# A change to a kernel

A Trainium2 kernel in raw Bass. Each change is traced through the code before it is run; then its result is given, and at the end why.

## The inputs

From the reference program:

~~~python
D_MODEL = 1024
BATCH = 1
SEQ = 256
DEPTH = 2
MEM_LEN = 256
HEAD_DIM = 64
DIFF_HEADS = 4
DIFF_QK = 32
DIFF_V = 2 * DIFF_QK
MLA_HEADS = 4
MLA_Q_RANK = 256
MLA_KV_RANK = 128
MLA_NOPE = 64
MLA_ROPE = 32
MLA_V = 64
SWA_Q_HEADS = 8
SWA_KV_HEADS = 2
SWA_GROUP = SWA_Q_HEADS // SWA_KV_HEADS
SWA_WINDOW = 128
D_MIX = DIFF_HEADS * DIFF_V + MLA_HEADS * MLA_V + SWA_Q_HEADS * HEAD_DIM
IN_SIZES = [DIFF_HEADS * 2 * DIFF_QK, DIFF_HEADS * 2 * DIFF_QK, DIFF_HEADS * DIFF_V,
            MLA_Q_RANK, MLA_KV_RANK, MLA_ROPE,
            SWA_Q_HEADS * HEAD_DIM, SWA_KV_HEADS * HEAD_DIM, SWA_KV_HEADS * HEAD_DIM]
D_IN = sum(IN_SIZES)
IN_SPLITS = [int(v) for v in np.cumsum(IN_SIZES)[:-1]]
X_HEADS = 4
X_HEAD_DIM = D_MODEL // X_HEADS
D_FF = -(-8 * D_MODEL // (3 * 256)) * 256
N_ALIBI = DIFF_HEADS + SWA_Q_HEADS
QBLK = 128
ROPE_THETA = 10000.0
EPS = 1e-6
CTX_LEN = 256
GRID_W = 64
N_HEADS = 16
HEAD_DIM_2 = D_MODEL // N_HEADS
D_FF_2 = 2816
N_MIXERS = 2
def setup_inputs(seed=0):
    out = dict(first_inputs(seed))
    for name, value in second_inputs(seed + 1).items():
        if name != "x":
            out[name + "_2"] = value
    return out
def setup_inputs(seed=0):
    import zlib
    import numpy as np
    out = dict(_drawn_inputs(seed))
    spreads = {}
    factors = {'g_mix_post': 2.783,
     'diff_head_g': 3.191,
     'mla_q_norm_g': 8.0,
     'mla_kv_norm_g': 8.0,
     'g_x_pre': 3.321,
     'g_x_post': 3.268,
     'g_ffn_pre': 3.0,
     'g_ffn_post': 4.174,
     'ctx_2': 200.0,
     'ada_b_2': 3.881,
     'na_rpb_2': 64.0,
     'c_ctx_2': 8.0}
    for name, (base, spread) in spreads.items():
        noise = np.random.default_rng([zlib.crc32(name.encode()), seed]).standard_normal(out[name].shape)
        drawn = base * np.exp(spread * noise) if base else spread * noise
        out[name] = jnp.asarray(drawn.astype(out[name].dtype))
    for name, factor in factors.items():
        out[name] = (out[name] * factor).astype(out[name].dtype)
    return out
~~~

## The kernel

This version passes the check below. Parts that the changes do not touch are left out, as marked.

~~~python
import math
from contextlib import ExitStack, contextmanager
import numpy as np
import concourse.bass as bass
from concourse import mybir
ALU = mybir.AluOpType
ACT = mybir.ActivationFunctionType
F32 = mybir.dt.float32
F32R = mybir.dt.float32r
I32 = mybir.dt.int32
AX = mybir.AxisListType.X
P = 128
D = 1024
SEQ = 256
T = SEQ // P
KC = D // P
DEPTH = 2
GW = 512
UW = 1024
RING = 4
D_FF = 2816
FC = D_FF // P
FG = D_FF // 256
D_IN = 1952
IN_GW = D_IN // 4
# ... lines 26 to 32 left out
NA_H, NA_D, GRID = 16, 64, 64
RPB_H, RPB_W = 15, 31
N_ALIBI = DIFF_H + SWA_H
SLOPES = [2.0 ** (-8.0 * (i + 1) / N_ALIBI) for i in range(N_ALIBI)]
ALPHA = (2.0 * DEPTH) ** 0.25
# ... lines 38 to 44 stand in the diff
G_LN, B_LN = 94, 94 + 48
LAM_INIT = [0.8 - 0.6 * math.exp(-0.3 * l) for l in range(DEPTH)]
# ... lines 47 to 49 left out
START_LOADS = 9
R_X, R_Y, R_MEM = 8, 10, 30
R_SQ = (2, 6)
FOLDED = [(0, 0, 1, 3), (0, 0, 0, 3), (0, 1, 0, 6), (0, 2, 2, 0), (1, 0, 2, 3), (1, 1, 2, 6)]
TURN, OUT = 4, 6
# ... lines 55 to 57 left out
HALF_FIRST = 3
# ... lines 59 to 62 left out
ROOT = (C0, C1, C2)
# ... lines 64 to 95 left out
class Known:
    def __init__(self, eng, sems):
        self.eng, self.sems = eng, sems
# ... lines 99 to 101 left out
    def at(self, s, value):
        assert value > 0, (s, value)
        if self.turn is None:
            return value
        assert s in self.steps, s
        return self.turn * self.steps[s] + value
    def next(self, s, k=1):
        self.n[s] += k
        return self.at(s, self.n[s])
# ... lines 111 to 114 left out
    def last(self):
# ... lines 116 to 118 left out
        before = dict(self.n)
# ... lines 120 to 128 left out
def spread(ap, n, at=1):
    dims = [tuple(x) for x in ap.ap]
    return bass.AP(ap.tensor, ap.offset, dims[:at] + [(0, n)] + dims[at:])
def build(nc, ins, out):
    ctx = ExitStack()
    with ctx:
# ... lines 135 to 140 left out
        io = sb("io", [P, T, D])
# ... lines 142 to 180 left out
        zin, o, prob, probT, qkT, wk_sw, q96, k96, v_ml = stage_tiles(
# ... lines 182 to 202 left out
        _, pos_i, pos_c, pos_ci, pos_r, inv16, ang, dl, band, csig, lam_t = stage_tiles(
# ... lines 204 to 206 left out
        ps = ctx.enter_context(nc.psum_tensor("ps", [P, 8, 512], F32))
        ada_m = nc.dram_tensor("ada_m", (DEPTH, 2, 9 * D), F32, kind="Internal").ap()
        rpb_w = nc.dram_tensor("rpb_w", (NA_H, GRID, 7, GRID), F32, kind="Internal").ap()
# ... lines 210 to 270 left out
        sems = {s: ctx.enter_context(nc.semaphore(s)) for s in sem_names}
# ... lines 272 to 327 left out
        MAPS = {"mixer": (mixer_maps, prob, probT), "cross": (cross_maps, prob_x, probT_x), "na": (na_maps, prob_n, probT_n)}
        PROBS = {"mixer": 2, "na": 3}
        TILES = {"x": x, "io": io, "z": z, "o": o, "o_x": o_x, "o_n": qkv}
        def forward(stages):
            def do(name, *args, **kw):
                if name in stages:
                    stages[name](*args, **kw)
# ... lines 335 to 338 left out
            for l in range(DEPTH):
# ... lines 340 to 347 left out
                do("products_y", f"w_out{l}", keys=True, ada_load=True, done=2)
# ... lines 349 to 354 left out
                do("products_q", f"w_xq{l}")
# ... lines 356 to 362 stand in the diff
                do("load_rows", [("g_ffn_post", l)])
                do("ffn_in", f"w_ffn_in{l}", rms=True, ada=True)
# ... lines 365 to 371 stand in the diff
            do("ffn_out", "ffn_w_out_200", ada=ADA_OUTS, then=dict(src="x", mod=(0, 0)))
            do("ln", "io", 0.5, FC)
            for i in range(DEPTH):
                do("ffn_in", f"ffn_w_in_2{i}0", ada=i == 0, aside=i == 0)
                ln_rows(i, 0, 2, 0)
                do("ffn_out", f"ffn_w_out_2{i}0", ada=ADA_OUTS if i == 0 else (), then=dict(src="z", folded=0) if i == 0 else None)
                do("ln", "x", 0.5, FC, folded=None if i == 0 else 4)
                if i == 0:
                    do("na_tables")
                    do("products", "na_w_kv", 4, GW, "kv_n", then=dict(src="z", folded=1), aside=True)
# ... lines 382 to 413 left out
                tile = {"zin": zin, "q_x": tok_x, "qkv": qkv, "bch": bch}[dst]
# ... lines 415 to 424 left out
        def _(sp):
            my = Known(sp, sems)
            group = [0]
            stored = [0]
            asked = []
            made = [0]
            n_kv = [0]
            def renewed(*_, **kw):
                made[0] += 1
            def start():
                for dst, src in ((x[:, :, :], ins["x"][0].rearrange("(t p) d -> p t d", p=P)),
                                 (ident[:, :], ins["ident"]), (cols[:, :], ins["cols"])):
                    sp.dma_start(dst, src).then_inc(sems["start_x"], 16)
                sp.wait_ge(sems["zeroed"], my.next("zeroed"))
            def ada_unit(g, j, at=None):
                if g > 0:
                    sp.wait_ge(sems["ada_steps"], my.at("ada_steps", my.n["ada_steps"] + (2 * j + 2) * ada_vectors(g - 1)))
                src = ins["ada_w_2"][g * 4 + j] if at is None else ins["ada_w_2"][bass.ds(at * 4 + (g * 4 + j), 1), :, :].rearrange("o p w -> p (o w)")
                sp.dma_start(ada_land[:, j, :], src).then_inc(*my.up(f"ada_in{j}", 16))
# ... lines 444 to 448 left out
            def ada_store(at=None):
                g = stored[0]
                stored[0] += 1
                layer, columns = ada_columns_of(g, at)
                sp.wait_ge(sems["ada_sum"], my.next("ada_sum"))
                sp.dma_start(ada_m[layer, :, columns], ada_o[:, :]).then_inc(*my.up("ada_stored", 16))
            def ada_bias(g, at=None):
                layer, columns = ada_columns_of(g, at)
                for who in range(ada_vectors(g)):
                    sp.dma_start(ada_b[who:who + 1, :], ins["ada_b_2"][layer:layer + 1, columns]).then_inc(*my.up("ada_bias_in", 16))
# ... lines 459 to 466 left out
            def stream(w, first, count, extra=None, rolled=True):
                src = ins[w]
                width = src.shape[2]
                extra = extra or {}
                def unit(at):
# ... lines 472 to 474 left out
                    if u - RING + 1 > 0:
                        sp.wait_ge(sems["lo_ready"], my.at("lo_ready", u - RING + 1))
                    sp.dma_start(land[:, slot, 0:width], at).then_inc(*my.up(f"landed{slot}", 16))
# ... lines 478 to 498 left out
            def ada_extra(starts):
                extra = {}
                for start in starts:
                    g = group[0]
                    group[0] += 1
                    for j in range(4):
                        extra.setdefault(start + j, []).append(lambda g=g, j=j: ada_begin(g, j))
                    extra.setdefault(start + 4, []).append(lambda g=g: ada_finish(g))
                return {at: (lambda steps=steps: [step() for step in steps]) for at, steps in extra.items()}
            def products(w, groups, width, dst, then=None, aside=False):
# ... lines 509 to 521 stand in the diff
            def ffn_in(w, rms=False, ada=False, aside=False):
                if not ada:
# ... lines 524 to 526 left out
                src, u0, g0 = ins[w], my.n["units"], group[0]
                times = (FG - 1) // 2
                both = ada_vectors(g0)
                assert ada_vectors(g0 + times - 1) == ada_vectors(g0 - 1) == both and stored[0] == g0 - 1
                with my.turns(times, units=8, lo_ready=8, ada_steps=KC * both, ada_sum=1, ada_stored=16, ada_bias_in=16 * both,
                              **{f"ada_in{j}": 16 for j in range(4)}, **{f"landed{s}": 32 for s in range(RING)}) as i:
                    for k in range(8):
                        u = my.n["units"]
                        my.n["units"] += 1
                        sp.wait_ge(sems["lo_ready"], my.at("lo_ready", u - RING + 1))
                        sp.dma_start(land[:, u % RING, :], src[bass.ds(i * 8 + (4 + k), 1), :, :].rearrange("o p w -> p (o w)")
                                     ).then_inc(*my.up(f"landed{u % RING}", 16))
                        if k < 4:
                            ada_begin(g0, k, i)
                    ada_finish(g0, i)
# ... lines 542 to 557 stand in the diff
                                        ada_m[layer, who].rearrange("(v p) -> v p", p=P)).then_inc(*my.up("mrow_in", 16))
            def load_bias(h):
                for r in range(4):
                    sp.dma_start(bias_n(h)[(r % 2) * GRID:(r % 2 + 1) * GRID, r // 2, :],
                                 rpb_w[h, :, 3 - r:7 - r, :].rearrange("c a b -> c (a b)")
                                 ).then_inc(sems[f"bias_in{h % NA_BIAS}"], 16)
            def load_tables():
                ada_store()
                sp.wait_ge(sems["ada_steps"], my.at("ada_steps", my.n["ada_steps"] + KC * ada_vectors(ADA_GROUPS * DEPTH - 1)))
                sp.wait_ge(sems["rpb_out"], 16 * 7)
                sp.dma_start(mask_n[:, :, :], ins["na_mask"]).then_inc(sems["na_in"], 16)
                sp.dma_start(ada_land[:, 1, T * SEQ:T * SEQ + 128], ins["na_rope"]).then_inc(sems["na_in"], 16)
# ... lines 570 to 573 left out
            def attend(which, l):
                before = my.n["max_ready"]
                my.n["max_ready"] += len(MAPS[which][0]())
                def biases():
                    for h in range(NA_BIAS, NA_H):
                        sp.wait_ge(sems["max_ready"], my.at("max_ready", before + 2 * T * ((h - NA_BIAS) // 2 + 1)))
# ... lines 580 to 582 left out
            def store_x():
                sp.wait_ge(sems["rpb_out"], my.at("rpb_out", 16 * 7))
                sp.wait_ge(sems["ada_stored"], my.at("ada_stored", my.n["ada_stored"]))
                sp.wait_ge(sems["x_new"], my.next("x_new", T * made[0]))
                sp.dma_start(out[0].rearrange("(t p) d -> p t d", p=P), x[:, :, :]).then_inc(*my.up("out_stored", 16))
                sp.wait_ge(sems["out_stored"], my.at("out_stored", 16))
# ... lines 589 to 595 left out
        def _(pool):
# ... lines 597 to 618 left out
            def step(ins_):
                ins_.then_inc(*my.up("normed_o"))
                pool.wait_ge(*my.last())
            def diff_norm(l):
                mean, guess, part, gain = (newton[:, j, 0:8] for j in range(4))
# ... lines 624 to 663 left out
        def _(act):
# ... lines 665 to 691 left out
            def start():
# ... lines 693 to 695 left out
                load(io[:, :, :], ins["mem"][0].rearrange("(t p) d -> p t d", p=P))
                load(pos_i[:, :], bass.AP(ins["positions"].tensor, 0, [(0, P), (1, SEQ)]))
                load(pos_ci[:, :], ins["pos_cols"])
                load(inv16[:, :], bass.AP(ins["inv16"].tensor, 0, [(0, P), (1, 16)]))
                load(dl[:, :, :, :].rearrange("p a b c -> p (a b c)"),
                     bass.AP(ins["diff_lambda"].tensor, 0, [(0, P), (1, DEPTH * 4 * DIFF_D)]))
                load(band[:, :, :], ins["band"])
                load(sinks[:, :, :].rearrange("p a b -> p (a b)"),
                     bass.AP(ins["swa_sinks"].tensor, 0, [(0, P), (1, DEPTH * SWA_H)]))
                load(ghead[:, :, :].rearrange("p a b -> p (a b)"),
# ... lines 706 to 712 stand in the diff
                act.wait_ge(sems["start_v"], my.next("start_v"))
                act.activation(lam[:, 4:8], lam[:, 0:4], ACT.Exp).then_inc(*my.up("start_act"))
                act.activation(cosb[:, :, :], ang[:, 2, :, :], ACT.Sin).then_inc(*my.up("start_act"))
                act.activation(sinb[:, :, :], ang[:, 1, :, :], ACT.Sin).then_inc(*my.up("start_act"))
            def products(w, groups, width, dst, then=None, aside=False):
                n["taken"] += groups
                if then is None:
# ... lines 720 to 736 left out
                split(1)
# ... lines 738 to 744 stand in the diff
                    act.wait_ge(sems["turned"], my.next("turned"))
                    for c in range(2):
                        k = 2 * kp + c
                        gain = G_MEM + 8 * l + k
# ... lines 749 to 754 stand in the diff
                act.wait_ge(sems["taken"], my.at("taken", n["taken"] - 1))
                for t in range(T):
                    act.activation(z[:, 0, 384 * t:384 * t + 256], zin[:, t, CQ:CQ + 256], ACT.Square,
                                          accum_out=stat[:, 16 + t:17 + t]).then_inc(*my.up("mla_sq"))
                    act.activation(z[:, 0, 384 * t + 256:384 * (t + 1)], zin[:, t, CKV:CKV + P], ACT.Square,
# ... lines 760 to 773 left out
            def products_q(w):
# ... lines 775 to 781 stand in the diff
                split(1)
                o_hi(3)
                n["split_lo"] += KC // 2
                if keys:
                    for kp in (0, 1):
                        copy_pair(keysT[:, 2 * kp:2 * kp + 2, :], kp)
                    split(1)
                    for kp in (2, 3):
                        copy_pair(keysT[:, 2 * kp:2 * kp + 2, :], kp)
                else:
                    split(3 - done)
# ... lines 793 to 797 left out
                    act.wait_ge(sems["taken"], my.at("taken", n["taken"]))
# ... lines 799 to 834 left out
            def mla_weights(l):
                act.dma_start(wq_up[:, :, :], ins["mla_w_q_up"][l].rearrange("(k p) n -> p k n", p=P)).then_inc(*my.up("mla_w_in", 16))
                act.dma_start(wkv_up[:, :], ins["mla_w_kv_up"][l]).then_inc(*my.up("mla_w_in", 16))
            def load_io(name):
                act.dma_start(io[:, :, :], ins[name][0].rearrange("(t p) d -> p t d", p=P)).then_inc(sems["io_in"], 16)
# ... lines 840 to 879 left out
            def ffn_out(w, ada=(), columns=None, then=None):
# ... lines 881 to 890 left out
            def rms(units, early=False, gain=None):
# ... lines 892 to 910 left out
                _, high = halves("x", gain)
# ... lines 912 to 916 left out
            def ln(src, res, units, early=False, folded=None):
                n["w_used"] += units
                n["y_ready"] += 1 if early else 2
                def variance(t):
                    act.wait_ge(sems["centred"], my.next("centred"))
                    act.activation(stat[:, 4 + t:5 + t], stat[:, 20 + t:21 + t], ACT.Copy, scale=-1.0 / D).then_inc(*my.up("shifted"))
                    act.wait_ge(*my.last())
                    act.activation(flat(keysT[:, 4 * t:4 * t + 4, :]), two_banks(2 * t), ACT.Square,
                                          bias=stat[:, 4 + t:5 + t], accum_out=stat[:, t:t + 1]).then_inc(*my.up("squares"))
                def normalise(t):
                    act.wait_ge(sems["rstd"], my.next("rstd"))
                    act.activation(stat[:, 12 + t:13 + t], stat[:, 4 + t:5 + t], ACT.Copy, scale=stat[:, 8 + t:9 + t]).then_inc(*my.up("shifted"))
                    act.wait_ge(*my.last())
# ... lines 930 to 1063 left out
        def _(dve):
# ... lines 1065 to 1067 left out
            def step(ins_):
                ins_.then_inc(*my.up("dve"))
                dve.wait_ge(*my.last())
            def rsqrt(dst, src, size, width, name="dve", count=1, room=None):
                m, part, half = ((newton if room is None else room)[:, j, 0:width] for j in range(3))
# ... lines 1073 to 1081 left out
                for turn in range(3):
                    step(dve.tensor_tensor(part, m, guess, ALU.mult))
                    step(dve.scalar_tensor_tensor(half, part, -0.5, guess, ALU.mult, ALU.mult))
                    last = turn == 2
# ... lines 1086 to 1090 left out
            def root(dst, squares, name):
                one, *two = squares
                mean, part, guess = ps[:, OUT + 1, 0:1], ps[:, OUT + 1, 1:2], newton[:, 3, 0:1]
# ... lines 1094 to 1098 left out
                for c in ROOT:
                    step(dve.tensor_scalar(part, mean, guess, guess, ALU.mult, ALU.mult))
                    last = c is ROOT[-1]
# ... lines 1102 to 1110 left out
                dve.tensor_copy(pick_r[:, :, :], pick[:, :, :]).then_inc(*my.up("taken", 2))
            def angles():
                dve.wait_ge(sems["start_in"], my.next("start_in", 16 * START_LOADS))
# ... lines 1114 to 1127 left out
            def distances():
                for t in range(T):
                    ins_ = dve.tensor_scalar(dist[:, t, :], pos_r[:, :], pos_c[:, t:t + 1], None, ALU.subtract)
                step(ins_)
                step(dve.scalar_tensor_tensor(dist[:, :, :], dist[:, :, :], -1.0, dist[:, :, :], ALU.mult, ALU.max))
                step(dve.tensor_tensor(dist_w[:, :, :], dist[:, :, :], band[:, :, :], ALU.add))
            def tables():
                dve.wait_ge(sems["squares"], my.next("squares", T))
                rsqrt(stat[:, R_MEM:R_MEM + T], stat[:, 28:28 + T], D, T)
                dve.wait_ge(sems["start_act"], my.next("start_act", 4))
                for l in range(DEPTH):
                    step(dve.tensor_tensor(lam[:, 8 + l:9 + l], lam[:, 5 + 2 * l:6 + 2 * l], lam[:, 4 + 2 * l:5 + 2 * l], ALU.subtract))
                    step(dve.tensor_scalar(lam[:, 8 + l:9 + l], lam[:, 8 + l:9 + l], LAM_INIT[l], None, ALU.subtract))
                step(dve.tensor_scalar(csig[:, :, :], csig[:, :, :], 1.0, None, ALU.add))
                step(dve.reciprocal(csig[:, :, :], csig[:, :, :]))
                step(dve.tensor_tensor(ccol[:, :, :], ccol[:, :, :], csig[:, :, :], ALU.mult))
            def rstd_x():
                dve.wait_ge(sems["squares"], my.next("squares", T))
                dve.wait_ge(*my.last())
# ... lines 1147 to 1201 left out
            def scaled_out(dst, g, width, b, rstd, name, by=2):
                dve.wait_ge(sems["w_used"], my.next("w_used", 4))
                to = product_columns(dst, g, width)
                for t in range(T):
                    ins_ = dve.tensor_scalar(to[:, t, :], ps[:, b + by * t, 0:width], stat[:, rstd + t:rstd + t + 1], None, ALU.mult)
                if dst == "zin" and g == 3:
                    at = WK - 3 * IN_GW
                    for t in range(T):
                        for half in range(2):
                            ins_ = dve.tensor_scalar(wk_sw[:, t, half * SWA_D:(half + 1) * SWA_D],
                                                     ps[:, b + by * t, at + (1 - half) * SWA_D:at + (2 - half) * SWA_D],
                                                     stat[:, rstd + t:rstd + t + 1], None, ALU.mult)
# ... lines 1214 to 1222 stand in the diff
                    for c in range(2):
                        k = 2 * kp + c
# ... lines 1225 to 1227 left out
                            m_hi[:, k, :].bitcast(F32), ALU.mult, ALU.subtract)
# ... lines 1229 to 1238 stand in the diff
            def rope_keys():
                dve.wait_ge(*my.last())
                at = KR - 2 * IN_GW
                for t in range(T):
# ... lines 1243 to 1245 left out
                    r = stat[:, R_X + t:R_X + t + 1]
# ... lines 1247 to 1251 left out
            def kv_out(g):
                scaled_out("kv_x", g, GW, KV_BANKS[g][0], R_MEM, "kv_taken", KV_BANKS[g][1] - KV_BANKS[g][0])
            def products_q(w):
                dve.wait_ge(*my.last())
                ada_sums()
# ... lines 1257 to 1266 stand in the diff
            def ffn_in(w, rms=False, ada=False, aside=False):
                if rms:
                    dve.wait_ge(*my.last())
                def gate(g, out=group_out):
                    dve.wait_ge(sems["silu_ready"], my.next("silu_ready"))
                    n["w_used"] += 4
                    for t in range(T):
                        got = out(g, t, 256, 512)
                        if rms:
                            ins_ = dve.scalar_tensor_tensor(hid[:, g % 2, t, :], got, stat[:, R_X + t:R_X + t + 1], sg[:, t, :],
# ... lines 1277 to 1281 left out
                if aside:
                    dve.wait_ge(*my.last())
                times = (FG - 1) // 2
                both = ada_vectors(ada_at[0])
                sums = dict(ada_steps=KC * both, ada_split=1, dve=1, ada_mm=1, ada_sum=1, ada_bias_in=16 * both, ada_stored=16,
                            **{f"ada_in{j}": 16 for j in range(4)}) if ada else {}
                with my.turns(times, silu_ready=2, w_used=8, taken=2, split_hi=2, split_lo=2, **sums) as i:
                    if ada:
                        ada_sums()
                    for g in (0, 1):
                        at = bass.ds(i * 4 + 2 * g, 2)
                        turned_lo(hid_lo[:, at, :], hid_hi[:, at, :], 0)
                        gate(g + 1)
                    if ada:
                        ada_rows_out()
# ... lines 1297 to 1311 stand in the diff
                dve.wait_ge(sems["rows_in"], my.next("rows_in", 16))
                def scale_y(t, half):
                    dve.wait_ge(sems["squares"], my.next("squares"))
                    b = bank(2 * t + half)
                    return dve.tensor_tensor(b, b, rows[:, 0, half * GW:(half + 1) * GW], ALU.mult)
                def new_x(t):
                    sq = R_SQ[t]
                    root(stat[:, R_Y + t:R_Y + t + 1], (stat[:, sq:sq + 1], stat[:, sq + 1:sq + 2]), "dve")
                    dve.wait_ge(*my.last())
# ... lines 1321 to 1393 left out
            def mixer_prep(l):
                dve.wait_ge(*my.last())
# ... lines 1396 to 1416 left out
            def attend(which, l):
                make, _, _ = MAPS[which]
# ... lines 1419 to 1494 left out
            def products_na():
                dve.wait_ge(sems["na_in"], my.next("na_in", 32))
                dve.wait_ge(*my.last())
# ... lines 1498 to 1509 left out
            def rope_out(b, to):
# ... lines 1511 to 1528 left out
                dve.wait_ge(*my.last())
            def conv():
                dve.wait_ge(*my.last())
# ... lines 1532 to 1535 left out
                def convolve(kp):
                    dve.wait_ge(sems["conv_u"], my.next("conv_u"))
                    dve.wait_ge(*my.last())
                    for c in range(2):
# ... lines 1540 to 1547 left out
                        if c == 0:
                            dve.wait_ge(*my.last())
# ... lines 1550 to 1557 left out
            def ada_sums():
                g = ada_at[0]
                both = ada_vectors(g)
                for k in range(KC):
                    if k % 2 == 0:
                        dve.wait_ge(sems[f"ada_in{k // 2}"], my.next(f"ada_in{k // 2}", 16))
                    w = ada_land[:, k // 2, (k % 2) * GW:(k % 2 + 1) * GW]
                    for who in range(both):
                        acc = ps[:, ADA_ACC + who, :]
                        c = ccol[:, k, who:who + 1]
                        if k == 0:
                            ins_ = dve.tensor_scalar(acc, w, c, None, ALU.mult)
                        else:
                            dve.wait_ge(sems["ada_steps"], my.at("ada_steps", n["ada_steps"] - both + 1))
                            ins_ = dve.scalar_tensor_tensor(acc, w, c, acc, ALU.mult, ALU.add)
                        ins_.then_inc(*my.up("ada_steps"))
                if g > 0:
                    dve.wait_ge(sems["ada_mm"], my.at("ada_mm", n["ada_mm"]))
                dve.wait_ge(*my.last())
                for who in range(both):
                    ins_ = dve.tensor_copy(ada_hi[:, who, :], ps[:, ADA_ACC + who, :])
                step(ins_)
                for who in range(both):
                    ins_ = dve.tensor_tensor(ada_lo[:, who, :], ps[:, ADA_ACC + who, :], ada_hi[:, who, :].bitcast(F32), ALU.subtract)
                ins_.then_inc(*my.up("ada_split"))
            def ada_rows_out():
                g = ada_at[0]
                ada_at[0] += 1
                dve.wait_ge(sems["ada_mm"], my.next("ada_mm"))
                dve.wait_ge(sems["ada_bias_in"], my.next("ada_bias_in", 16 * ada_vectors(g)))
                if g > 0:
                    dve.wait_ge(sems["ada_stored"], my.next("ada_stored", 16))
                dve.tensor_tensor(ada_o[:, :], ps[0:2, ADA_OUT, :], ada_b[:, :], ALU.add).then_inc(*my.up("ada_sum"))
            def ada_columns(part):
                dve.wait_ge(sems["turned_v"], my.next("turned_v"))
                of = (slice(0, 2), slice(2, 3))[part]
                step(dve.tensor_copy(mcol[:, of, :], bank(ADA_OUT, 3 * P).rearrange("p (a b) -> p a b", a=3)[:, of, 0:72]))
                for v in (1, 4, 7):
                    ins_ = dve.tensor_scalar(mcol[:, of, v * KC:(v + 1) * KC], mcol[:, of, v * KC:(v + 1) * KC], 1.0, None, ALU.add)
                ins_.then_inc(*my.up("mcol"))
                dve.wait_ge(*my.last())
            def ada_folds(part):
                for j, (layer, norm, m, v) in enumerate(FOLDED):
                    if m // 2 != part:
                        continue
                    scale, shift = mcol[:, m, (v + 1) * KC:(v + 2) * KC], mcol[:, m, v * KC:(v + 1) * KC]
                    at = (layer * 3 + norm) * KC
                    dve.tensor_tensor(fold[:, j, 0, :], cols[:, G_LN + at:G_LN + at + KC], scale, ALU.mult)
                    step(dve.tensor_tensor(fold[:, j, 1, :], cols[:, B_LN + at:B_LN + at + KC], scale, ALU.mult))
                    step(dve.tensor_tensor(fold[:, j, 1, :], fold[:, j, 1, :], shift, ALU.add))
# ... lines 1608 to 1614 left out
        def _(pe):
# ... lines 1616 to 1621 left out
            def start():
                pe.wait_ge(sems["start_x"], my.next("start_x", 16 * 3))
# ... lines 1624 to 1631 stand in the diff
                    pe.wait_ge(sems["o_taken"], my.at("o_taken", n["o_taken"]))
            def product(u, a, k, left_hi, left_lo, outs, width, first, last):
                slot = u % RING
                for t in (outs if isinstance(outs, dict) else range(T)):
                    lh, ll = left_hi[:, k, t * P:(t + 1) * P], left_lo[:, k, t * P:(t + 1) * P]
                    for dst, col in outs[t]:
                        wh = w_hi[:, slot, a * width + col:a * width + col + dst.shape[1]]
                        wl = w_lo[:, slot, a * width + col:a * width + col + dst.shape[1]]
                        pe.matmul(dst, lh, wh, start=first, stop=False)
# ... lines 1641 to 1646 left out
            def group(banks, width, new=False, after=None):
                for j in range(4):
                    if new:
                        pe.wait_ge(sems["split_lo"], my.at("split_lo", n["split_lo"] - 3 + j))
                    u = n["units"]
                    n["units"] += 1
                    pe.wait_ge(sems["lo_ready"], my.at("lo_ready", u + 1))
                    for a in range(2):
                        k = 2 * j + a
                        done = product(u, a, k, h_hi, h_lo, [[(bank(b, width), 0)] for b in banks], width, k == 0, k == KC - 1)
                    done.then_inc(*my.up("w_used"))
                    if after and j in after:
                        after[j]()
# ... lines 1660 to 1718 left out
                        pe.wait_ge(sems["taken"], my.at("taken", n["taken"] - 1))
# ... lines 1720 to 1723 left out
            def turn_mem(l):
                def ready(t):
                    if t == 0 and l == 0:
                        pe.wait_ge(sems["start_in"], 16 * START_LOADS)
                    elif t == 0:
                        pe.wait_ge(sems["io_in"], my.next("io_in", 16))
                pe.wait_ge(sems["taken"], my.at("taken", n["taken"] - 1))
                turn_free(out=True)
# ... lines 1732 to 1738 stand in the diff
                def keys(src, col, of):
                    if of[0] == 0:
# ... lines 1741 to 1750 left out
                        pe.wait_ge(sems["taken"], my.at("taken", n["taken"]))
# ... lines 1752 to 1756 left out
                    pe.wait_ge(sems["taken"], my.at("taken", n["taken"] - 1))
                    group((g % 2, g % 2 + 2), GW, after=turned_in(g))
                    n["taken"] += 1
            def products(w, groups, width, dst, then=None, aside=False):
# ... lines 1761 to 1763 left out
                if then:
                    for g in range(2, groups):
                        pe.wait_ge(sems["taken"], my.at("taken", n["taken"] - 1))
                        if g == groups - 1:
                            make_h(**then, now=True)
                            group_by_tile((1, 3), width)
                        else:
                            group((g % 2, g % 2 + 2), width)
# ... lines 1772 to 1774 left out
                with my.turns(groups // 2 - 1, units=8, lo_ready=8, w_used=8, taken=2):
                    for g in range(2):
# ... lines 1777 to 1787 stand in the diff
                    c0 = n["copied"]
                    if keys:
                        n["copied"] += KC // 2
                        turn_key("io", 0, 0, c0)
                        turn_key("io", 0, 1, c0)
                        after[0] = lambda: [turn_key("io", 0, kp, c0) for kp in (2, 3)]
                    for j in range(done + 1, 4):
                        out_unit(j)
                    n["split_lo"] += KC // 2
                if sums:
                    after[2] = ada_sum
                group_by_tile((1, 3), GW, after=after)
            def turn_hid(g):
                pe.wait_ge(sems["taken"], my.at("taken", n["taken"]))
# ... lines 1802 to 1808 left out
            def ffn_in(w, rms=False, ada=False, aside=False):
# ... lines 1810 to 1813 left out
                sums = dict(ada_split=1, ada_mm=1, ada_sum=1) if ada else {}
                with my.turns(times, units=8, lo_ready=8, w_used=8, taken=2, split_lo=2, turned=2, **sums):
                    for g in range(2):
                        pe.wait_ge(sems["taken"], my.at("taken", n["taken"] - 1))
# ... lines 1818 to 1823 left out
            def ffn_out(w, ada=(), columns=None, then=None):
                def part(u, k, outs):
                    return product(u, 0, k, hid_hi, hid_lo, {t: [(bank(2 * t + half), half * GW) for half in of] for t, of in outs.items()},
                                   UW, k == 0, k == FC - 1)
                first = HALF_FIRST
                pe.wait_ge(sems["taken"], my.at("taken", n["taken"] - 1))
                u = n["units"]
                n["units"] += first
                for k in range(first):
                    pe.wait_ge(sems["lo_ready"], my.at("lo_ready", u + k + 1))
                    part(u + k, k, {0: (1,), 1: (1,)})
                pe.wait_ge(sems["taken"], my.at("taken", n["taken"]))
                for k in range(first):
                    part(u + k, k, {0: (0,), 1: (0,)}).then_inc(*my.up("w_used"))
                turn_hid(FG - 1)
                for k in range(first, FC - 4):
                    u = n["units"]
                    n["units"] += 1
                    pe.wait_ge(sems["lo_ready"], my.at("lo_ready", u + 1))
# ... lines 1843 to 1851 stand in the diff
                n["units"] += 4
                for half in range(2):
                    for j in range(4):
                        if half == 0:
                            pe.wait_ge(sems["lo_ready"], my.at("lo_ready", u + j + 1))
                        done = part(u + j, FC - 4 + j, {0: (half,)})
                    done.then_inc(*my.up("y_ready"))
                for j in range(4):
                    part(u + j, FC - 4 + j, {1: (0, 1)}).then_inc(*my.up("w_used"))
# ... lines 1861 to 1932 left out
            def turn_key(src, col, kp, c0):
                tile = {"tok_x": tok_x, "qkv": qkv, "io": io}[src]
# ... lines 1935 to 1937 left out
            def turn_keys(src, col, dst):
                pe.wait_ge(sems["taken"], my.at("taken", n["taken"]))
                if dst is qT_n:
# ... lines 1941 to 1948 stand in the diff
                c0 = n["copied"]
# ... lines 1950 to 1953 left out
                def turn_latent(i):
                    col = (CQ, CQ + P, CKV)[i]
                    turn([[zin[:, t, col:col + P] for t in range(T)]], bank_free(i), "turned")
# ... lines 1957 to 1960 left out
                pe.wait_ge(sems["taken"], my.at("taken", n["taken"] - 1))
# ... lines 1962 to 1968 left out
                pe.wait_ge(sems["taken"], my.at("taken", n["taken"]))
# ... lines 1970 to 2037 left out
                    pe.wait_ge(sems["taken"], my.at("taken", n["taken"]))
# ... lines 2039 to 2053 left out
                    pe.wait_ge(sems["taken"], my.at("taken", n["taken"]))
                    pe.wait_ge(sems["copied"], my.at("copied", n["copied"] - 4))
                else:
                    pe.wait_ge(sems["taken"], my.at("taken", n["taken"] - 1))
# ... lines 2058 to 2066 left out
                            pe.wait_ge(sems["taken"], my.at("taken", n["taken"]))
# ... lines 2068 to 2089 left out
                            pe.wait_ge(sems["taken"], my.at("taken", n["taken"]))
# ... lines 2091 to 2106 left out
                pe.wait_ge(sems["taken"], my.at("taken", n["taken"]))
# ... lines 2108 to 2121 left out
            def ada_sum():
                g = ada_at[0]
                ada_at[0] += 1
                both = ada_vectors(g)
                pe.wait_ge(sems["ada_split"], my.next("ada_split"))
                if g > 0:
                    pe.wait_ge(sems["ada_sum"], my.at("ada_sum", n["ada_sum"]))
                for who in range(both):
                    pe.matmul(ps[0:2, ADA_OUT, :], pick_r[:, who, :], ada_hi[:, who, :], start=(who == 0), stop=False)
                    done = pe.matmul(ps[0:2, ADA_OUT, :], pick_r[:, who, :], ada_lo[:, who, :], start=False, stop=(who == both - 1))
                done.then_inc(*my.up("ada_mm"))
                n["ada_sum"] += 1
            def ada_columns(part):
                pe.wait_ge(sems["ada_sum"], my.at("ada_sum", n["ada_sum"]))
                of = ((0, 1), (2,))[part]
                pe.wait_ge(sems["mrow_in"], my.next("mrow_in", 16 * len(of)))
                for s in of:
                    done = pe.transpose(ps[:, ADA_OUT, s * P:s * P + 72], mrow[:, s, :], ident[0:72, 0:72])
                done.then_inc(*my.up("turned_v"))
                n["mcol"] += 1
# ... lines 2142 to 2151 left out
def columns(*vectors):
# ... lines 2153 to 2168 left out
def kernel(**inputs):
# ... lines 2170 to 2195 left out
    ins = {k: nc.dram_tensor(k + "_dram", a.shape, mybir.dt.from_np(a.dtype), kind="ExternalInput").ap()
# ... lines 2197 to 2201 left out
~~~

## The check

Each version is built for the chip and then run in the instruction-level simulator with its race detector on. The run must end, and the outputs must be finite and agree with the reference within bounds. A version can fail by a data race, a semaphore race, a deadlock, NaN or inf, wrong values, a read of memory that it has not written, or a refusal by the build. The simulator fills memory that was never written with NaN and refuses most reads of bytes that still belong to an earlier tile. The race detector takes semaphore waits and drains, with what follows from them, as order. Queue order serves between TensorE's matmuls and transposes, except in the row-tile case below; on another engine it does not order a compute instruction's write after an earlier compute instruction's read, whatever the distance. It also counts as data races, when nothing orders them, two engines on one PSUM bank and 32-partition quadrant, reads included; two matmuls from different row tiles of one tiling mode into one bank and quadrant; and two Pool instructions in which different Q7 cores both read or both write the same 16 partitions, the cores being counted from each operand's start partition. A wait on an engine's compute instruction covers its earlier compute instructions. Most reads of SBUF or PSUM bytes last written under another tensor's name are refused, padding included.

## Change 1, to the kernel above

~~~diff
--- before.py
+++ after.py
@@ -38,7 +38,7 @@
 ADA_SLOTS = 4
 ADA_GROUPS = 18
 ADA_BOTH = 10
-ADA_OUTS = (7, 12, 17)
+ADA_OUTS, ADA_OUTS_2, COLUMNS_AT = (7, 12, 17), (7, 13), 9
 FAR = 1e30
 G_MIX, G_X, G_MEM, G_FFN, G_MQ, G_MKV, G_CONV = 0, 16, 32, 48, 64, 68, 70
 N_COLS = 94 + 2 * 48
@@ -356,7 +356,7 @@
                 do("turn_keys", "tok_x", 0, qT_x)
                 do("attend", "cross", l)
                 do("turn_o", "o_x")
-                do("products_y", f"w_xo{l}", ada_load=True, sums=True)
+                do("products_y", f"w_xo{l}", ada_load=True, sums=1 + l)
                 do("rms", 8, early=True, gain=G_FFN + 8 * l)
                 do("square_x")
                 do("rstd_x")
@@ -365,7 +365,7 @@
                 if l == DEPTH - 1:
                     do("load_io", "ctx_2")
                 last = l == DEPTH - 1
-                do("ffn_out", f"w_ffn_out{l}", ada=ADA_OUTS, columns=0 if last else None, then=dict(src="io", mod=(1, 0)) if last else None)
+                do("ffn_out", f"w_ffn_out{l}", ada=ADA_OUTS if l == 0 else ADA_OUTS_2, columns=0 if last else None, then=dict(src="io", mod=(1, 0)) if last else None)
                 do("rms", FC, gain=None if last else G_MIX + 8 * (l + 1))
             do("ffn_in", "ffn_w_in_200", ada=True)
             ln_rows(0, 1, 2, 0)
@@ -509,13 +509,18 @@
                 first = 8 if w == "na_w_kv" else 0
                 stream("na_w_qkv" if w == "na_w_kv" else w, first, 4 * groups)
             def kv_weights(w):
+                if n_kv[0] == 0:
+                    for j in range(7):
+                        src = bass.AP(ins["na_rpb_2"].tensor, (4 + j) * RPB_W + 15,
+                                      [(RPB_H * RPB_W, NA_H), (-1, GRID), (1, GRID)])
+                        sp.dma_start(rpb_w[:, :, j, :], src).then_inc(sems["rpb_out"], 16)
                 stream(w, 0, KV_UNITS)
                 n_kv[0] = my.n["units"]
-            def products_y(w, keys=False, ada_load=False, sums=False, done=0):
+            def products_y(w, keys=False, ada_load=False, sums=0, done=0):
                 if not ada_load:
                     stream(w, 0, 8)
                     return
-                extra = ada_extra([3 if keys else 0])
+                extra = ada_extra([3] if keys else [0, 3][0:sums])
                 if keys:
                     extra[3] = lambda had=extra[3], u=n_kv[0]: (sp.wait_ge(sems["w_used"], my.at("w_used", u)), had())
                 stream(w, 0, 8, extra, rolled=False)
@@ -542,16 +547,12 @@
                 group[0] += times
                 stored[0] += times - 1
             def ffn_out(w, ada=(), columns=None, then=None):
-                extra = ada_extra([at - 5 for at in ada])
+                extra = ada_extra([at - 2 for at in ada])
                 if columns is not None:
-                    extra[FC - 10] = lambda had=extra.get(FC - 10), n=columns: (had and had(), ada_rows(n))
+                    extra[3] = lambda: stored[0] < group[0] and stored[0] < ADA_GROUPS and ada_store()
+                    extra[5] = lambda had=extra.get(5): (ada_rows(columns), had and had())
                 stream(w, 0, FC, extra, rolled=not extra)
             def ada_rows(part):
-                if part == 0:
-                    for j in range(7):
-                        src = bass.AP(ins["na_rpb_2"].tensor, (4 + j) * RPB_W + 15,
-                                      [(RPB_H * RPB_W, NA_H), (-1, GRID), (1, GRID)])
-                        sp.dma_start(rpb_w[:, :, j, :], src).then_inc(sems["rpb_out"], 16)
                 sp.wait_ge(sems["ada_stored"], 16 * ADA_GROUPS * (part + 1))
                 for s, (layer, who) in (((0, (0, 0)), (1, (0, 1))), ((2, (1, 0)),))[part]:
                     sp.dma_start(mrow[:, s, :],
@@ -706,7 +707,6 @@
                      bass.AP(ins["diff_head_g"].tensor, 0, [(0, P), (1, DEPTH * DIFF_V)]))
                 split(RING)
             def tables():
-                act.wait_ge(sems["start_in"], my.next("start_in", 16 * START_LOADS))
                 for t in range(T):
                     act.activation(z[:, t, :], io[:, t, :], ACT.Square, accum_out=stat[:, 28 + t:29 + t]).then_inc(*my.up("squares"))
                 act.activation(csig[:, :, :], ccol[:, :, :], ACT.Exp, scale=-1.0).then_inc(*my.up("start_act"))
@@ -738,7 +738,7 @@
             def products_in(l):
                 split(2 * RING)
                 if l == 0:
-                    tables()
+                    act.wait_ge(sems["start_in"], my.next("start_in", 16 * START_LOADS))
                 else:
                     act.wait_ge(sems["ada_steps"], ada_steps_of(10 * l))
                 for kp in range(KC // 2):
@@ -749,6 +749,8 @@
                         done = act.activation(m_hi[:, k, :], ps[:, TURN + kp, c * SEQ:(c + 1) * SEQ], ACT.Copy, scale=cols[:, gain:gain + 1])
                     done.then_inc(*my.up("split_hi"))
                 n["split_lo"] += KC // 2
+                if l == 0:
+                    tables()
                 split(RING)
                 n["w_used"] += 16
                 n["taken"] += 4
@@ -775,7 +777,7 @@
                 split(8)
                 n["w_used"] += 8
                 n["taken"] += 2
-            def products_y(w, keys=False, ada_load=False, sums=False, done=0):
+            def products_y(w, keys=False, ada_load=False, sums=0, done=0):
                 if not done:
                     split(4)
                     return
@@ -1214,9 +1216,9 @@
                 ins_.then_inc(*my.up(name))
             def products_in(l):
                 dve.wait_ge(*my.last())
+                scaled_out("zin", 0, IN_GW, 0, R_X, "taken")
                 if l == 0:
                     angles()
-                scaled_out("zin", 0, IN_GW, 0, R_X, "taken")
                 scaled_out("zin", 1, IN_GW, 1, R_X, "taken")
                 for kp in range(KC // 2):
                     dve.wait_ge(sems["split_hi"], my.next("split_hi"))
@@ -1229,10 +1231,11 @@
                     ins_.then_inc(*my.up("split_lo"))
                 if l == 0:
                     tables()
-                    distances()
                 dve.wait_ge(sems["w_used"], my.at("w_used", n["w_used"] + 4))
                 rope_keys()
                 scaled_out("zin", 2, IN_GW, 0, R_X, "taken")
+                if l == 0:
+                    distances()
                 dve.wait_ge(sems["mla_sq"], my.next("mla_sq", 2 * T))
                 rsqrt(stat[:, 24:28], stat[:, 16:20], (256, P), 2 * T, room=ps[:, 0, 0:16].rearrange("p (j n) -> p j n", j=4))
                 scaled_out("zin", 3, IN_GW, 1, R_X, "taken")
@@ -1257,10 +1260,10 @@
                 for g in range(2):
                     scaled_out("q_x", g, GW, g, R_X, "taken")
                 ada_rows_out()
-            def products_y(w, keys=False, ada_load=False, sums=False, done=0):
+            def products_y(w, keys=False, ada_load=False, sums=0, done=0):
                 if done:
                     o_lo(3)
-                if sums:
+                for _ in range(sums):
                     dve.wait_ge(*my.last())
                     ada_sums()
                     ada_rows_out()
@@ -1297,15 +1300,15 @@
                         ada_at[0] += times - 1
                 turned_lo(hid_lo[:, FC - 2:FC, :], hid_hi[:, FC - 2:FC, :], 0)
             def ffn_out(w, ada=(), columns=None, then=None):
-                for at in ada:
-                    ada_sums()
-                    ada_rows_out()
-                if columns is not None:
-                    ada_columns(columns)
+                for at in (*ada[0:1], None, *ada[1:]):
+                    if at is None and columns is not None:
+                        ada_columns(columns)
+                        ada_folds(columns)
+                    elif at is not None:
+                        ada_sums()
+                        ada_rows_out()
                 if then:
                     make_h(**then)
-                if columns is not None:
-                    ada_folds(columns)
             def rms(units, early=False, gain=None):
                 n["w_used"] += units
                 n["y_ready"] += 1 if early else 2
@@ -1624,8 +1627,10 @@
                 free_by("taken", my.next("taken", 2))
             def free_by(name, first, second=None):
                 free.update({0: (name, first), 1: (name, first if second is None else second)})
-            def turn_free(out=False):
+            def turn_free(out=False, but=()):
                 for s in ("copied", "split_lo", "affine", "probs_copied", "mcol", "ada_sum"):
+                    if s in but:
+                        continue
                     if n[s] > 0:
                         pe.wait_ge(sems[s], my.at(s, n[s]))
                 if out and n["o_taken"] > 0:
@@ -1732,7 +1737,8 @@
                 turn_all("io", "turned", ready)
             def products_q(w):
                 group_by_tile((0, 2), GW, fresh=True)
-                group((1, 3), GW, after={2: ada_sum})
+                group((1, 3), GW)
+                ada_sum()
                 n["taken"] += 2
             def products_na():
                 c0 = [0]
@@ -1777,11 +1783,11 @@
                         pe.wait_ge(sems["taken"], my.at("taken", n["taken"] - 1))
                         group((g, g + 2), width)
                         n["taken"] += 1
-            def products_y(w, keys=False, ada_load=False, sums=False, done=0):
+            def products_y(w, keys=False, ada_load=False, sums=0, done=0):
                 pe.wait_ge(sems["taken"], my.at("taken", n["taken"]))
                 after = {}
                 if not done:
-                    group((0, 2), GW, True)
+                    group((0, 2), GW, True, after={3: ada_sum} if sums > 1 else None)
                 else:
                     out_unit(done)
                     turn_heads_o("mixer" if keys else "na", 3)
@@ -1843,9 +1849,9 @@
                     part(u, k, {0: (0, 1), 1: (0, 1)}).then_inc(*my.up("w_used"))
                     if k in ada:
                         ada_sum()
+                    if k == COLUMNS_AT and columns is not None:
+                        ada_columns(columns)
                 pe.wait_ge(sems["split_lo"], my.at("split_lo", n["split_lo"]))
-                if columns is not None:
-                    ada_columns(columns)
                 if then:
                     make_h(**then, now=True)
                 u = n["units"]
@@ -1941,8 +1947,10 @@
                     n["shaped"] += 1
                 if n["shaped"] > 0:
                     pe.wait_ge(sems["shaped"], my.at("shaped", n["shaped"]))
-                turn_free()
+                turn_free(but=("ada_sum",))
                 for kp in range(KC // 2):
+                    if kp == 1:
+                        pe.wait_ge(sems["ada_sum"], my.at("ada_sum", n["ada_sum"]))
                     turn_key(src, col, kp, n["copied"])
                 n["copied"] += KC // 2
             def mixer_prep(l):
~~~

### Trace

1. Hunks in order.
 - Constants: `ADA_OUTS_2 = (7, 13)`, `COLUMNS_AT = 9`.
 - `forward`: `sums=1 + l` for `w_xo`; `ADA_OUTS_2` in the last layer's `ffn_out`.
 - SP: the seven `rpb_w` DMAs move to the first `kv_weights`; `products_y` takes starts `[0, 3][0:sums]`; `ffn_out` starts move from `at - 5` to `at - 2`, with an early `ada_store` at unit 3 and `ada_rows` at 5.
 - ACT: `tables()` (z, stat, csig, lam, cosb, sinb) moves after the `m_hi` copies.
 - DVE: `angles()` moves behind zin group 0, `distances()` behind zin group 2; `products_y` loops over `sums`; `ffn_out` puts columns and folds after its first ada group.
 - PE: `turn_free(but=...)`; the `products_q` sum after its group; a second `ada_sum` in `products_y`; `ada_columns` at k = 9; `turn_keys` waits for `ada_sum` at kp 1.

2. Group count. `times = (11-1)//2 = 5`. Layer 0: w_out 1, w_xo 1, `ffn_in` 5, `ffn_out` 3, total 10 (groups 0 to 9). Layer 1: 1 + 2 + 5 + 2 = 10 (10 to 19). The total of 20 is as before, so `ffn_w_in_200` still starts at g0 = 20. In layer 1 `ffn_in` covers 13 to 17, so groups 0 to 17, all 18 of `ADA_GROUPS`, are begun before `ffn_out`. DVE and PE agree: DVE loops `sums` twice; PE has `after={3: ada_sum}` plus `after[2]`. The counts close.

3. Stores. `ffn_in` asserts `stored[0] == g0 - 1` and adds `times - 1`; with one store in its body, `stored` is 17 after groups 13 to 17. At unit 3 of `ffn_out`, `stored[0] < group[0]` (17 < 20) and 17 < 18 hold, so group 17 is stored. `ada_rows` at unit 5 waits 16*18, met by that store. Does `ada_finish(18)` at unit 9 then store again? Its body is left out. `ffn_w_in_200` needs `stored == 19`: 18 now, so finish 18 must store nothing and finish 19 must store 18. A body that stores only what is behind g gives this; an unconditional one would trip the assert. Not decidable from the printed lines.

4. Two loads in `w_xo` of layer 1. Group 11 begins at units 0 to 3 and finishes at 4; group 12 begins at 3 to 6 and finishes at 7, the last of 8 units. List order puts group 11's j=3 before group 12's j=0 at unit 3, and finish 11 before group 12's j=1 at unit 4. Group 12's j=0 precedes finish 11. Its wait is `my.n["ada_steps"] + (2 * j + 2) * ada_vectors(g - 1)`, right only if n already holds the steps before group 11. The line that advances n is left out: advanced at j == 3 it is right, advanced in finish the wait would pass early and overwrite `ada_land[:, 0]`. This stays open and counts as risk.

5. Progress in that product. SP at unit 3 waits for DVE on group 11's k = 0, 1, which need only `ada_in0`, loaded at unit 0. PE's first group needs units 0 to 3, then `ada_sum` waits `ada_split`; DVE gets there after group 11's four loads. DVE `ada_rows_out` needs bias 11 and store 10, both due at finish 11, unit 4. Group 12 sums after that; PE waits for them after j = 2 of the second product, unit 6, where SP has issued j = 3. Finish 12 at unit 7 stores group 11, which DVE has already summed. No cycle appears. PE's second write of `ADA_OUT` waits `ada_sum`.

6. `ffn_out`, three groups: starts 5, 10, 15, finishes 9, 14, 19, all below FC = 22. PE sums at 7, 12, 17, inside `range(3, 18)`. After k = 7 PE needs `ada_in3`, issued at unit 8, where SP waits `lo_ready` 5 and the previous group's `ada_steps`. At 17 it needs unit 18, `lo_ready` 15. Finish 19 needs `lo_ready` 16. These precede PE's stall; no deadlock.

7. `ffn_out`, layer 1: starts 5 and 11, finishes 9 and 15. At k = 9 PE `ada_columns` waits `ada_sum` for group 18, whose DVE add needs bias 18 from unit 9 and store 17 from unit 3. `mrow_in` comes from unit 5. Could PE's `ada_sum` at k = 13 overwrite `ADA_OUT` while DVE copies `mcol` out? PE waits `ada_split` of group 19; DVE issues that after `ada_columns`, whose copy is in `step`, which waits for completion. The bank is ordered. `ada_folds` reads `mcol` after `dve.wait_ge(*my.last())`.

8. `products_q` and `turn_keys`. DVE issues `ada_sums` before the scaling and `ada_rows_out` after, so PE's later sum delays nothing DVE needs earlier. DVE's `ADA_ACC` reads precede `ada_split`, which PE has waited on. With `ada_sum` skipped for kp 0, only an `ADA_OUT` in kp 0's bank would collide; the number is left out, but kp 1 waits explicitly, so the split by bank is deliberate in form. The PSUM page makes such a same-bank overlap a collision; no printed line shows one.

9. Mixer start. ACT waits `start_in` before the `m_hi` copies, then `tables()` waits `start_v`, raised by DVE `angles()` after zin group 0. That group needs four units, split by ACT's earlier `split(RING)` in `start`. No cycle: DVE's m_lo loop waits `split_hi`, issued before `tables()`. DVE `tables()` waits `squares` and four `start_act` (two Exp, two Sin, csig among them), then `rope_keys` reads the sin and cos tables safely. ACT's later `z` squares at `mla_sq` follow on the same engine after a `taken` wait.

10. `distances()` now follows `rope_keys` and zin group 2. It reads `pos_r`, `pos_c`, `band`, tiles of a shared stage area. The printed group-2 write goes only to `zin`; `wk_sw` is written at g == 3, after `distances()`. The writes in `rope_keys` are left out; its destination could matter only if it lies over those tiles. `step` orders each of its own reads after writes.

11. `rpb_w` moves earlier: its source is an input, its destination an internal DRAM tensor; `load_tables` still waits `16 * 7`. `n_kv[0] == 0` holds only once, so the increment stays 112.

12. Weighing. Every chain that can be traced closes: counts, store 17 before `ada_rows`, and the `ADA_OUT` handover. The riskiest new access is group 12's `ada_land[:, 0]` load, closed by the `ada_steps` wait in `ada_unit` if its base is advanced at the last begin; a data race is the alternative. The early store's pairing with `ada_finish` is the other unseen point. No printed line fails, and the guard on the early store fits a finish that stores only what is behind. The forecast is a pass, with moderate confidence.

Verdict before the run: it passes the check (chance of passing: 57 in 100).

### Result

The version passed the check.

## Why change 1 passed

A near version deadlocked:

~~~text
DeadlockException: Deadlock detected!
simulate(): machine quiescent with 42 timeline(s) still parked — deadlock:
  core 0 I-12134: parked on SemWait { wait: SyncWait { sync_type: semaphore, id: 109, ant_name: Some("taken"), wait_mode: sem_ge_imm, wait_value: Some(36), wait_reg: None }, receive_overhead_ns: 29 }
  core 0 I-12151: 
~~~

From that version to this one (the hunks that bear on the fault; 6 others are left out):

~~~diff
--- before.py
+++ after.py
@@ -357,5 +357,5 @@
                 do("attend", "cross", l)
                 do("turn_o", "o_x")
-                do("products_y", f"w_xo{l}", ada_load=True, sums=True)
+                do("products_y", f"w_xo{l}", ada_load=True, sums=1 + l)
                 do("rms", 8, early=True, gain=G_FFN + 8 * l)
                 do("square_x")
@@ -366,5 +366,5 @@
                     do("load_io", "ctx_2")
                 last = l == DEPTH - 1
-                do("ffn_out", f"w_ffn_out{l}", ada=ADA_OUTS, columns=0 if last else None, then=dict(src="io", mod=(1, 0)) if last else None)
+                do("ffn_out", f"w_ffn_out{l}", ada=ADA_OUTS if l == 0 else ADA_OUTS_2, columns=0 if last else None, then=dict(src="io", mod=(1, 0)) if last else None)
                 do("rms", FC, gain=None if last else G_MIX + 8 * (l + 1))
             do("ffn_in", "ffn_w_in_200", ada=True)
@@ -517,9 +517,9 @@
                 stream(w, 0, KV_UNITS)
                 n_kv[0] = my.n["units"]
-            def products_y(w, keys=False, ada_load=False, sums=False, done=0):
+            def products_y(w, keys=False, ada_load=False, sums=0, done=0):
                 if not ada_load:
                     stream(w, 0, 8)
                     return
-                extra = ada_extra([3 if keys else 0])
+                extra = ada_extra([3] if keys else [0, 3][0:sums])
                 if keys:
                     extra[3] = lambda had=extra[3], u=n_kv[0]: (sp.wait_ge(sems["w_used"], my.at("w_used", u)), had())
@@ -550,5 +550,6 @@
                 extra = ada_extra([at - 2 for at in ada])
                 if columns is not None:
-                    extra[2] = lambda: ada_rows(columns)
+                    extra[3] = lambda: stored[0] < group[0] and stored[0] < ADA_GROUPS and ada_store()
+                    extra[5] = lambda had=extra.get(5): (ada_rows(columns), had and had())
                 stream(w, 0, FC, extra, rolled=not extra)
             def ada_rows(part):
~~~

The likeliest place to break was `ada_rows(0)`, where SP waits `sems["ada_stored"], 16 * ADA_GROUPS * (part + 1)`, that is 288. SP itself issues the stores that raise this semaphore, so every needed store must stand earlier on SP's own queue.

In the near version each `w_xo` carried one group. Layer 1 then used group 10 in `w_out`, 11 in `w_xo` and 12 to 16 in `ffn_in`. After that `stored[0]` is 11 + 5 = 16, which gives 256. The near version's `extra[2] = lambda: ada_rows(columns)` waited for 288 at unit 2, while group 17 only began at unit 5. SP waited for stores behind its own wait. The message names `taken` at 36; that is likely an engine parked downstream, since SP's wait is not in the printed part.

Here `sums=1 + l` with `[0, 3][0:sums]` gives layer 1's `w_xo` groups 11 and 12, so `ffn_in` takes 13 to 17 and leaves `stored[0]` at 17. The `ada_store()` in `extra[3]` issues the eighteenth store, and `extra[5]` runs `ada_rows(columns)` before `had()` begins group 18. `ADA_OUTS_2` keeps the layer at ten groups.

The rule comes from the code: a queue cannot meet a wait with work it issues later.

The trace in hindsight. Steps 2 and 3 decided it: groups 0 to 17 begun before `ffn_out`, 17 stores after `ffn_in`, the eighteenth at unit 3, then the wait for 288 at unit 5. The recount agrees.

Step 12 ranked the `ada_land` load as riskiest; by the code the near version broke at the 288 wait, and step 12 lists that wait only among the closed chains.

Steps 3, 4, 8 and 10 rested partly on left-out lines: `ada_finish`, the advance of `ada_steps`, the number of `ADA_OUT`, and the body of `rope_keys`. Step 8's "deliberate in form" was a guess. The pass settles these doubts for the simulator: the store assert held, and no race was found on those accesses. No chip run is shown.

To carry over. When a change moves a wait on a queue that also issues the awaited stores, count the stores issued ahead of that wait and compare them with its value, including how many groups the earlier phases now take.
